# A change to a kernel

A Trainium2 kernel in Tile. Each change is traced through the code before it is run; then its result is given, and at the end why.

## The inputs

From the reference program:

~~~python
D_MODEL = 2048
BATCH = 1
SEQ = 512
DEPTH = 1
D_MIX = D_MODEL
NSA_HEADS = 16
NSA_KV_GROUPS = 4
NSA_REP = NSA_HEADS // NSA_KV_GROUPS
HEAD_DIM = 64
NSA_WIDTH = NSA_HEADS * HEAD_DIM
GMLP_WIDTH = D_MIX - NSA_WIDTH
GMLP_GROUPS = 8
GMLP_GROUP_DIM = GMLP_WIDTH // GMLP_GROUPS
GMLP_CHUNK = 128
CMP_BLOCK = 32
CMP_STRIDE = 16
CMP_HIDDEN = 256
SEL_BLOCK = 64
SEL_TOPK = 16
WINDOW = 512
Q_BLOCK = 128
N_BRANCH = 3
Q_COLS = NSA_WIDTH
KV_COLS = NSA_KV_GROUPS * HEAD_DIM
GATE_COLS = NSA_HEADS * N_BRANCH
IN_COLS = Q_COLS + 6 * KV_COLS + GATE_COLS + 2 * GMLP_WIDTH
D_FF = 5632
CONV_WIDTH = 3
NORM_EPS = 1e-6
LN_EPS = 1e-5
NEG_BIG = -1e30
SEL_BIG = 1e9
kernel_name = "hybrid_nsa_gmlp_convffn"
_drawn_inputs = setup_inputs
def setup_inputs(seed: int = 0) -> dict:
    key = jax.random.key(seed)
    ks = jax.random.split(key, 18)
    f32 = jnp.float32
    nrm = lambda k, shape, s: jax.random.normal(k, shape, f32) * s
    return {
        "x": nrm(ks[0], (BATCH, SEQ, D_MODEL), 1.0),
        "attn_norm_w": 1.0 + nrm(ks[1], (D_MODEL,), 0.02),
        "w_in": nrm(ks[2], (D_MODEL, IN_COLS), D_MODEL ** -0.5),
        "q_norm_w": 1.0 + nrm(ks[3], (HEAD_DIM,), 0.02),
        "k_norm_w": 1.0 + nrm(ks[4], (N_BRANCH, HEAD_DIM), 0.02),
        "cmp_pos": nrm(ks[5], (2, CMP_BLOCK, HEAD_DIM), 0.1),
        "cmp_w1": nrm(ks[6], (2, CMP_BLOCK * HEAD_DIM, CMP_HIDDEN), (CMP_BLOCK * HEAD_DIM) ** -0.5),
        "cmp_w2": nrm(ks[7], (2, CMP_HIDDEN, HEAD_DIM), CMP_HIDDEN ** -0.5),
        "gmlp_ln_w": 1.0 + nrm(ks[8], (GMLP_WIDTH,), 0.02),
        "gmlp_ln_b": nrm(ks[9], (GMLP_WIDTH,), 0.02),
        "spatial_w": nrm(ks[10], (GMLP_GROUPS, GMLP_CHUNK, GMLP_CHUNK), 0.5 * GMLP_CHUNK ** -0.5),
        "spatial_b": 1.0 + nrm(ks[11], (GMLP_GROUPS, GMLP_CHUNK), 0.1),
        "w_out": nrm(ks[12], (D_MIX, D_MODEL), D_MIX ** -0.5),
        "ffn_norm_w": 1.0 + nrm(ks[13], (D_MODEL,), 0.02),
        "w_up": nrm(ks[14], (D_MODEL, 2 * D_FF), D_MODEL ** -0.5),
        "conv_w": nrm(ks[15], (CONV_WIDTH, 2 * D_FF), CONV_WIDTH ** -0.5),
        "conv_b": nrm(ks[16], (2 * D_FF,), 0.02),
        "w_down": nrm(ks[17], (D_FF, D_MODEL), D_FF ** -0.5),
    }
def setup_inputs(seed=0):
    import zlib
    import numpy as np
    out = dict(_drawn_inputs(seed))
    spreads = {}
    factors = {'attn_norm_w': 4.316,
     'q_norm_w': 8.0,
     'k_norm_w': 8.0,
     'gmlp_ln_w': 8.0,
     'gmlp_ln_b': 8.0,
     'ffn_norm_w': 4.065,
     'conv_b': 4.262}
    for name, (base, spread) in spreads.items():
        noise = np.random.default_rng([zlib.crc32(name.encode()), seed]).standard_normal(out[name].shape)
        drawn = base * np.exp(spread * noise) if base else spread * noise
        out[name] = jnp.asarray(drawn.astype(out[name].dtype))
    for name, factor in factors.items():
        out[name] = (out[name] * factor).astype(out[name].dtype)
    return out
~~~

## The kernel

This version passes the check below. Parts that the changes do not touch are left out, as marked.

~~~python
from contextlib import ExitStack
import numpy as np
import concourse.bass as bass
import concourse.tile as tile
from concourse import mybir
from concourse.masks import make_identity
from concourse._compat import with_exitstack
F32 = mybir.dt.float32
F32R = mybir.dt.float32r
I32 = mybir.dt.int32
AF = mybir.ActivationFunctionType
ALU = mybir.AluOpType
PSUM = bass.MemoryType.PSUM
DRAM = bass.MemoryType.DRAM
P = 128
T = 512
D = 2048
KT = D // P
NH, NG, R, DH = 16, 4, 4, 64
NCMP, CS, CB = 31, 16, 32
FF = 5632
FT = FF // P
NEG = -1e34
FLOOR = -1e31
SLOPES = np.power(2.0, -8.0 * np.arange(1, NH + 1) / NH).astype(np.float32)
S1, S2, S3 = 368, 320, 384
FILL = (1, 4, 2, 1)
CHUNKS = (12, 12, 10, 10)
@with_exitstack
def layer(ctx: ExitStack, tc: tile.TileContext, xT, xtok, anw, fnw, w_kc, w_zv, w_zu, w_s1, w_s2, w_s3,
          w_q, cw1, cw2, cpos, qnw, knw, lnw, lnb, spw, spb, woa, wob, wu, wd, cv, dtab, ctab, out):
    nc = tc.nc
    V, A, G, TE = nc.vector, nc.scalar, nc.gpsimd, nc.tensor
    def pool(name, bufs=1, side=None, **kw):
        return tc.tile_pool(name=name, bufs=bufs, side=side, reuse_waits="tile", **kw)
    const = ctx.enter_context(pool("const"))
    ctx_b = ExitStack()
    ctx_g = ExitStack()
    acst = ctx_b.enter_context(pool("acst", side="right"))
    ident = const.tile([P, P], F32, name="ident")
    make_identity(nc, ident)
    ones = const.tile([P, 1], F32, name="ones")
    V.memset(ones, 1.0)
    anw_s = acst.tile([P, KT], F32, name="anw_s")
    nc.sync.dma_start(anw_s, anw)
    warm = const.tile([P, 1], F32, name="warm")
    A.activation(warm, ones, AF.Gelu_apprx_tanh)
    fnw_s = const.tile([P, KT], F32, name="fnw_s")
    G.dma_start(fnw_s, fnw)
    cv_s = const.tile([P, 2 * FT, 4], F32, name="cv_s")
    G.dma_start(cv_s, cv)
    qnw_s = acst.tile([P, NH, DH], F32, name="qnw_s")
    G.dma_start(qnw_s[:, 0], qnw.to_broadcast([P, DH]))
    for h in range(NH - 1, -1, -1):
        G.tensor_scalar(qnw_s[:, h], qnw_s[:, 0], float(np.float32(DH ** -0.5 / float(SLOPES[h]))), None, op0=ALU.mult)
    dist = acst.tile([P, T], F32, name="dist")
    G.dma_start(dist, dtab)
    cdist = acst.tile([P, 4, 32], F32, name="cdist")
    G.dma_start(cdist, ctab)
    knw_s = acst.tile([P, 3, DH], F32, name="knw_s")
    for i in range(3):
        G.dma_start(knw_s[:, i], knw[i:i + 1].to_broadcast([P, DH]))
    cpos_s = acst.tile([P, 2, 16], F32, name="cpos_s")
    G.dma_start(cpos_s, cpos)
    gates = acst.tile([P, 4, 48], F32, name="gates")
    rstd = const.tile([P, 4], F32, name="rstd")
    rrow = const.tile([P, T], F32, name="rrow")
    small = ctx.enter_context(pool("small", 2))
    def rsqrt(dst, x):
        n = x.free_size() if hasattr(x, "free_size") else x.shape[-1]
        t = small.tile([P, 32], F32, tag="nt", name="nt")[:, :n]
        ti = small.tile([P, 32], I32, tag="nti", name="nti")[:, :n]
        y = small.tile([P, 32], F32, tag="ny", name="ny")[:, :n]
        V.tensor_scalar(ti, x.bitcast(I32), 1, None, op0=ALU.logical_shift_right)
        V.tensor_scalar(y.bitcast(I32), ti, -1.0, float(0x5F3759DF), op0=ALU.mult, op1=ALU.add)
        for i in range(3):
            V.tensor_tensor(t, x, y, op=ALU.mult)
            V.tensor_tensor(t, t, y, op=ALU.mult)
            V.tensor_scalar(t, t, -0.5, 1.5, op0=ALU.mult, op1=ALU.add)
            V.tensor_tensor(y if i < 2 else dst, y, t, op=ALU.mult)
    def mean_rsqrt(dst, ss, n, eps):
        m = small.tile([P, 32], F32, tag="nm", name="nm")[:, :ss.shape[-1]]
        V.tensor_scalar(m, ss, 1.0 / n, eps, op0=ALU.mult, op1=ALU.add)
        rsqrt(dst, m)
    wraw = ctx.enter_context(pool("wraw", 3))
    wsp = ctx.enter_context(pool("wsp", 3))
    chunks = []
    for j in range(8):
# ... lines 89 to 121 left out
    def load_next(parts=1):
        if len(raws) < len(chunks):
            ap, n = chunks[len(raws)]
            t = wraw.tile([P, 1024], F32, tag="wraw", name="wraw")[:, :n]
            for i in range(parts):
                s = slice(n * i // parts, n * (i + 1) // parts)
                nc.sync.dma_start(t[:, s], ap[:, s])
            raws.append((t, n))
    def split_part(t, n, hi, lo, j, parts, eng):
        s = slice(n * j // parts, n * (j + 1) // parts)
        A.copy(hi[:, s], t[:, s])
        eng.tensor_tensor(lo[:, s], t[:, s], hi[:, s].bitcast(F32), op=ALU.subtract)
    def split_next(parts=0):
        i = len(splits)
        if i < len(chunks):
# ... lines 137 to 139 left out
            hi = wsp.tile([P, 1024], F32R, tag="whi", name="whi")[:, :n]
            lo = wsp.tile([P, 1024], F32R, tag="wlo", name="wlo")[:, :n]
            if not parts:
                parts = 2 if i == 0 else 1
                for j in range(parts):
                    split_part(t, n, hi, lo, j, parts, V)
            splits.append((hi, lo))
            return t, n, hi, lo
    def next_w():
        i = st["i"]
        st["i"] += 1
        while len(splits) < min(i + 2, len(chunks)):
            split_next()
        return splits[i]
    pend = []
    def later(n, fn, *a):
        pend.append([n, fn, a])
    def tick():
        for e in list(pend):
            e[0] -= 1
            if e[0] <= 0:
                pend.remove(e)
                e[1](*e[2])
    def mm3(o, ah, al, bh, bl, start, stop):
        TE.matmul(o, ah, bh, start=start, stop=False)
        TE.matmul(o, ah, bl, start=False, stop=False)
        TE.matmul(o, al, bh, start=False, stop=stop)
    def panel_fm(banks, hs, nk, hook=None):
        for j in range(nk // 2):
            hi, lo = next_w()
            for c in range(4):
                for k in range(2):
                    kt = 2 * j + k
                    w = slice(k * 512 + c * 128, k * 512 + c * 128 + 128)
                    mm3(banks[c], hi[:, w], lo[:, w], hs[kt][0], hs[kt][1], kt == 0, kt == nk - 1)
            if hook:
                hook(j)
            tick()
    def panel_tm(banks, hs, n, hook=None):
        for j in range(8):
            hi, lo = next_w()
            for t in range(4):
                s = slice(t * 128, t * 128 + 128)
                for k in range(2):
                    kt = 2 * j + k
                    w = slice(k * n, k * n + n)
                    o = banks[t][:, :n]
                    TE.matmul(o, hs[kt][0][:, s], hi[:, w], start=kt == 0, stop=False)
                    TE.matmul(o, hs[kt][0][:, s], lo[:, w], start=False, stop=False)
                    TE.matmul(o, hs[kt][1][:, s], hi[:, w], start=False, stop=kt == 15)
            if hook:
                hook(j)
            tick()
    def split(dh, dl, x, eng=None):
        A.copy(dh, x)
        (eng or V).tensor_tensor(dl, x, dh.bitcast(F32), op=ALU.subtract)
    KC = [acst.tile([P, P], F32R, name=f"kc{i}") for i in range(2)]
    VC = acst.tile([32, NG, P], F32R, name="vc")
    dram = ctx.enter_context(pool("dram", space=DRAM))
    QD = [dram.tile([P, R * T], F32R, name=f"qd{g}") for g in range(NG)]
    KD = [dram.tile([P, NG, 4, 2, P], F32R, name=f"kd{i}") for i in range(2)]
    VD = [dram.tile([P, 1024], F32R, name=f"vd{g}") for g in range(NG)]
    AD = [dram.tile([P, 4, 4, P], F32R, name=f"ad{g}") for g in range(NG)]
    with pool("h") as hp, \
            pool("pan", space=PSUM) as pan, \
            pool("mis", 4, space=PSUM) as mis:
        def newpanel():
            return [pan.tile([P, T], F32, tag=f"pb{i}", name=f"pb{i}") for i in range(4)]
        def row_bcast():
            b = pan.tile([P, T], F32, tag="pb0", name="rowb")
            for t in range(4):
                TE.transpose(b[:, t * 128:(t + 1) * 128], rstd[:, t:t + 1].to_broadcast([P, P]), ident)
            A.copy(rrow, b)
        H = []
        for k in range(KT):
            H.append((hp.tile([P, T], F32R, name=f"hh{k}"), hp.tile([P, T], F32R, name=f"hl{k}")))
        gm = ExitStack()
        gm1 = gm.enter_context(pool("gm1"))
        v_s = gm1.tile([P, 4, 1024], F32, name="v_s")
        vsum = gm1.tile([P, 2, 4], F32, name="vsum")
        with pool("cmp") as cp, pool("xin", 3) as xin:
            banks = [mis.tile([P, T], F32, tag="misc", name=f"kv{i}") for i in range(4)]
            ssq = cp.tile([P, 4, 2], F32, name="ssq")
            def load_x(j):
                x2 = xin.tile([P, 2, T], F32, tag="x2", name="x2")
                for k in range(2):
                    nc.sync.dma_start(x2[:, k], xT[j, :, k * T:(k + 1) * T])
                    if j == 0 and k == 0:
                        load_next(2)
                if j == 0:
                    load_next()
                for k in range(2):
                    kt = 2 * j + k
                    A.activation(H[kt][0], x2[:, k], AF.Copy, scale=anw_s[:, kt:kt + 1])
                    V.scalar_tensor_tensor(H[kt][1], x2[:, k], anw_s[:, kt:kt + 1], H[kt][0].bitcast(F32),
                                           op0=ALU.mult, op1=ALU.subtract)
            def sumsq(i):
                t, hf = divmod(i, 2)
                xt = xin.tile([P, 1024], F32, tag="x2", name="xt")
                G.dma_start(xt, xtok[t * 128:(t + 1) * 128, hf * 1024:(hf + 1) * 1024])
                A.activation(xt, xt, AF.Square, accum_out=ssq[:, t, hf:hf + 1])
            load_x(0)
            load_x(1)
            def hook(j):
                if j + 2 < 8:
                    load_x(j + 2)
                if j == 0:
                    sumsq(7)
                if j < 7:
                    sumsq(j)
                if j == 7:
                    s4 = small.tile([P, 4], F32, name="s4")
                    V.tensor_tensor(s4, ssq[:, :, 0], ssq[:, :, 1], op=ALU.add)
                    mean_rsqrt(rstd, s4, D, 1e-6)
                    later(1, row_bcast)
            panel_fm(banks, H, KT, hook)
            BLK = [None, None]
            z = cp.tile([P, 16 * NG], F32, name="z")
            V.memset(z, 0.0)
            def blocks(v, banks):
                bh = cp.tile([P, 16, NG, 32], F32R, tag="bh", name="bh", bufs=2)
                bl = cp.tile([P, 16, NG, 32], F32R, tag="bl", name="bl", bufs=2)
                for b in (bh, bl):
                    V.tensor_copy(b[:, :, :, 31], z.rearrange("p (a b) -> p a b", a=16))
                for f in range(2):
                    raw = cp.tile([P, T], F32, tag="raw", name="raw", bufs=2)
                    V.tensor_tensor(raw, banks[2 * v + f], rrow, op=ALU.mult)
                    for gp in range(2):
                        g = 2 * f + gp
                        rg = cp.tile([P, T], F32, tag="rg", name="rg", bufs=2)
# ... lines 270 to 273 left out
                        bt = cp.tile([P, 2, 8, 31], F32, tag="bt", name="bt")
                        for i in range(2):
                            V.tensor_tensor(bt[:, i], rv[:, :, i:i + NCMP, 0],
                                            cpos_s[:, v, 8 * i:8 * i + 8].rearrange("p (l o) -> p l o", o=1)
                                            .to_broadcast([P, 8, NCMP]), op=ALU.add)
                        bt = bt.rearrange("p i l n -> p (i l) n")
                        A.copy(bh[:, :, g, :31], bt)
                        V.tensor_tensor(bl[:, :, g, :31], bt, bh[:, :, g, :31].bitcast(F32), op=ALU.subtract)
                BLK[v] = bh, bl
            for v in range(2):
                later(1 + v, blocks, v, banks)
            def compress(v):
                bh, bl = BLK[v]
                o = mis.tile([P, T], F32, tag="misc", name="co")[:, :256]
                for j in range(4):
                    hi, lo = next_w()
                    for k in range(4):
                        l2 = 4 * j + k
                        w = slice(k * 256, k * 256 + 256)
                        ah = bh[:, l2].rearrange("p g n -> p (g n)")
                        al = bl[:, l2].rearrange("p g n -> p (g n)")
                        TE.matmul(o, ah, hi[:, w], start=l2 == 0, stop=False)
                        TE.matmul(o, ah, lo[:, w], start=False, stop=False)
                        TE.matmul(o, al, hi[:, w], start=False, stop=l2 == 15)
                ge = cp.tile([P, 256], F32, tag="ge", name="ge", bufs=2)
                A.activation(ge, o, AF.Gelu_apprx_tanh)
                w2 = cp.tile([P, 2, DH], F32, tag="w2", name="w2")
                G.dma_start(w2, cw2[v].rearrange("p (k d) -> p k d", k=2))
                w2h = cp.tile([P, 2, DH], F32R, tag="w2h", name="w2h", bufs=2)
                w2l = cp.tile([P, 2, DH], F32R, tag="w2l", name="w2l", bufs=2)
                split(w2h, w2l, w2)
                later(1, compress2, v, ge, w2h, w2l)
            def compress2(v, ge, w2h, w2l):
                tb = mis.tile([P, T], F32, tag="misc", name="ct")
                for k in range(2):
                    TE.transpose(tb[:, k * 128:(k + 1) * 128], ge[:, k * 128:(k + 1) * 128], ident)
                gh = cp.tile([P, 256], F32R, tag="gh", name="gh")
                gl = cp.tile([P, 256], F32R, tag="gl", name="gl")
                split(gh, gl, tb[:, :256])
                later(1, compress3, v, gh, gl, w2h, w2l)
            def compress3(v, gh, gl, w2h, w2l):
                o2 = mis.tile([P, T], F32, tag="misc", name="co2")[:, :DH]
                for k in range(2):
                    s = slice(k * 128, k * 128 + 128)
                    TE.matmul(o2, gh[:, s], w2h[:, k], start=k == 0, stop=False)
                    TE.matmul(o2, gh[:, s], w2l[:, k], start=False, stop=False)
                    TE.matmul(o2, gl[:, s], w2h[:, k], start=False, stop=k == 1)
                if v == 0:
                    cs = small.tile([P, 1], F32, name="cs")
                    sq = cp.tile([P, DH], F32, tag="sq", name="sq")
                    A.activation(sq, o2, AF.Square, accum_out=cs)
                    cr = small.tile([P, 1], F32, name="cr")
                    mean_rsqrt(cr, cs, DH, 1e-6)
                    kd = cp.tile([P, 2, DH], F32, tag="kd", name="kd")
                    for i in range(2):
                        V.scalar_tensor_tensor(kd[:, i], o2, cr, knw_s[:, 0], op0=ALU.mult, op1=ALU.mult)
                    later(1, compress4, kd)
                else:
                    vt = cp.tile([P, P], F32R, tag="vt", name="vt")
                    split(vt[:, :DH], vt[:, DH:], o2)
                    for g in range(NG):
                        A.copy(VC[:, g], vt[g * 32:(g + 1) * 32].bitcast(F32))
            def compress4(kd):
                tk = mis.tile([P, T], F32, tag="misc", name="ctk")[:, :P]
                TE.transpose(tk, kd.rearrange("p a d -> p (a d)"), ident)
                split(KC[0], KC[1], tk)
            for p in range(2):
                banks = newpanel()
                panel_tm(banks, H, 512, lambda j: compress(p) if j == (5, 1)[p] else None)
                for t in range(4):
                    A.activation(v_s[:, t, p * 512:(p + 1) * 512], banks[t], AF.Gelu_apprx_tanh,
                                 scale=rstd[:, t:t + 1], accum_out=vsum[:, p, t:t + 1])
        bp = ctx_g.enter_context(pool("b", side="right"))
        BB = [[bp.tile([P, T], F32R, name=f"bb{f}_{i}") for i in range(2)] for f in range(8)]
        with pool("ln") as gp:
            lnw_s = gp.tile([P, 1024], F32, name="lnw_s")
            G.dma_start(lnw_s, lnw.to_broadcast([P, 1024]))
            lnb_s = gp.tile([P, 1024], F32, name="lnb_s")
            G.dma_start(lnb_s, lnb.to_broadcast([P, 1024]))
            mu = gp.tile([P, 4], F32, name="mu")
            nmu = gp.tile([P, 4], F32, name="nmu")
            vss = gp.tile([P, 4], F32, name="vss")
            vr = gp.tile([P, 4], F32, name="vr")
            V.tensor_tensor(mu, vsum[:, 0], vsum[:, 1], op=ALU.add)
            V.tensor_scalar(nmu, mu, -1.0 / 1024, None, op0=ALU.mult)
            V.tensor_scalar(mu, mu, 1.0 / 1024, None, op0=ALU.mult)
            for t in range(4):
                jk = gp.tile([P, 1024], F32, tag="jk", name="jk")
                A.activation(jk, v_s[:, t], AF.Square, bias=nmu[:, t:t + 1], accum_out=vss[:, t:t + 1])
            mean_rsqrt(vr, vss, 1024, 1e-5)
            for t in range(4):
                V.tensor_scalar(v_s[:, t], v_s[:, t], mu[:, t:t + 1], vr[:, t:t + 1], op0=ALU.subtract,
                                op1=ALU.mult)
                V.tensor_tensor(v_s[:, t], v_s[:, t], lnw_s, op=ALU.mult)
                V.tensor_tensor(v_s[:, t], v_s[:, t], lnb_s, op=ALU.add)
        with pool("gm2") as gp:
            spb_s = gp.tile([P, 8, P], F32, name="spb_s")
            G.dma_start(spb_s.rearrange("p g t -> p (g t)"), spb.to_broadcast([P, 1024]))
            wth = gp.tile([P, 8, P], F32R, name="wth")
            wtl = gp.tile([P, 8, P], F32R, name="wtl")
            for i in range(2):
                gs = slice(4 * i, 4 * i + 4)
                wt = gp.tile([P, 4, P], F32, tag="wt", name="wt")
# ... lines 377 to 380 left out
            vmix = gp.tile([P, 8, T], F32, name="vmix")
            def mix(g):
                vh = gp.tile([P, 4, P], F32R, tag="vh", name="vh", bufs=2)
                vl = gp.tile([P, 4, P], F32R, tag="vl", name="vl", bufs=2)
                split(vh, vl, v_s[:, :, g * 128:(g + 1) * 128])
                o = mis.tile([P, T], F32, tag="misc", name="mo")
                for n in range(4):
                    mm3(o[:, n * 128:(n + 1) * 128], vh[:, n], vl[:, n], wth[:, g], wtl[:, g], True, True)
                V.tensor_tensor(vmix[:, g].rearrange("p (n t) -> p n t", n=4), o.rearrange("p (n t) -> p n t", n=4),
                                spb_s[:, g:g + 1].to_broadcast([P, 4, P]), op=ALU.add)
            for p in range(2):
                banks = newpanel()
                def hook(j):
                    if p == 0 and j >= 4:
                        mix(2 * (j - 4))
                        mix(2 * (j - 4) + 1)
                panel_fm(banks, H, KT, hook)
                for c in range(4):
                    f = 4 * p + c
                    u = gp.tile([P, T], F32, tag="u", name="u", bufs=2)
# ... lines 401 to 405 left out
        def heads_norm(y, n, w):
            x, sq = y[:, :, 1], y[:, :, 0]
            ss = small.tile([P, 32], F32, tag="hss", name="hss")[:, :n]
            V.tensor_tensor(sq, x, x, op=ALU.mult)
            V.tensor_reduce(ss, sq, axis=mybir.AxisListType.X, op=ALU.add)
            r = small.tile([P, 32], F32, tag="hr", name="hr")[:, :n]
            mean_rsqrt(r, ss, DH, 1e-6)
            V.tensor_tensor(x, x, r.rearrange("p (n o) -> p n o", o=1).to_broadcast([P, n, DH]), op=ALU.mult)
            V.tensor_tensor(x, x, w, op=ALU.mult)
        def evac(tk, banks, n):
            ys = []
            for t in range(4):
                y = tk.tile([P, n, 2, DH], F32, tag="y", name="y", bufs=4)
                A.activation(y[:, :, 1], banks[t][:, :n * DH].rearrange("p (h d) -> p h d", d=DH), AF.Copy,
                             scale=rstd[:, t:t + 1])
                ys.append(y)
            return ys
        with pool("tokq") as tk:
            QT = [tk.tile([P, 4, T], F32R, name=f"qt{g}") for g in range(NG)]
            def queries(q, t, p):
                heads_norm(q, 8, qnw_s[:, p * 8:p * 8 + 8])
                A.copy(q[:, :, 0].bitcast(F32R), q[:, :, 1])
                V.tensor_tensor(q[:, :, 1], q[:, :, 1], q[:, :, 0], op=ALU.subtract)
            def queries_t(q, t, p):
                for gl in range(2):
                    o = mis.tile([P, T], F32, tag="misc", name="qo")
                    for r in range(R):
                        TE.transpose(o[:, r * 128:(r + 1) * 128], q[:, gl * 4 + r].rearrange("p a d -> p (a d)"),
                                     ident)
                    dst = QT[2 * p + gl][:, :, t * 128:(t + 1) * 128]
                    ov = o.rearrange("p (r c) -> p r c", r=R)
                    if gl:
                        A.copy(dst, ov)
                    else:
                        V.tensor_copy(dst, ov)
            def qsave(g):
                nc.sync.dma_start(QD[g].bitcast(F32), QT[g].rearrange("p r t -> p (r t)").bitcast(F32))
            for p in range(2):
                banks = newpanel()
                panel_tm(banks, H, 512)
                for t, y in enumerate(evac(tk, banks, 8)):
                    later(t + 1, queries, y, t, p)
                    later(t + 3, queries_t, y, t, p)
                for i in range(2):
                    later(7 + i, qsave, 2 * p + i)
            banks = newpanel()
            panel_tm(banks, H, S1)
        grp0 = ctx_g.enter_context(pool("grp0", side="right"))
        def group_tiles(pl):
            return (pl.tile([P, R, T], F32R, tag="qt", name="qt"),
                    [pl.tile([P, 4, 2, P], F32R, tag=f"k{i}", name=f"k{i}") for i in range(2)],
                    pl.tile([P, 4, 2, P], F32R, tag="vt", name="vt"))
        def load_q(g, t):
            G.dma_start(t[0].rearrange("p r t -> p (r t)"), QD[g])
        def load_k(g, t):
            for i in range(2):
                G.dma_start(t[1][i], KD[i][:, g])
        def load_v(g, t):
            G.dma_start(t[2].rearrange("p k b c -> p (k b c)"), VD[g])
        first = group_tiles(grp0)
        with pool("tok") as tk:
            VT = tk.tile([P, NG, 4, 2, P], F32R, name="vt")
            def vsplit(t, src, g0, n, br):
                dst = VT[:, g0:g0 + n, t, br]
                s = src.rearrange("p (g d) -> p g d", d=DH)
                A.activation(dst[:, :, :DH], s, AF.Copy, scale=rstd[:, t:t + 1])
                V.scalar_tensor_tensor(dst[:, :, DH:], s, rstd[:, t:t + 1], dst[:, :, :DH].bitcast(F32),
                                       op0=ALU.mult, op1=ALU.subtract)
            def keys(kd, t, br):
                heads_norm(kd, NG, knw_s[:, 1 + br:2 + br].to_broadcast([P, NG, DH]))
                A.copy(kd[:, :, 0], kd[:, :, 1])
            def keys_t(kd, t, br):
                o = mis.tile([P, T], F32, tag="misc", name="ko")
                for g in range(NG):
                    TE.transpose(o[:, g * 128:(g + 1) * 128], kd[:, g].rearrange("p a d -> p (a d)"), ident)
                kh, kl = [tk.tile([P, NG, P], F32R, tag=f"ks{i}", name=f"ks{i}", bufs=2) for i in range(2)]
                split(kh, kl, o.rearrange("p (g c) -> p g c", g=NG))
                G.dma_start(KD[0][:, :, t, br], kh)
                G.dma_start(KD[1][:, :, t, br], kl)
            for t, y in enumerate(evac(tk, banks, NG)):
                later(t + 1, keys, y, t, 0)
                later(t + 3, keys_t, y, t, 0)
            for t in range(4):
                A.activation(gates[:, t], banks[t][:, 256:304], AF.Copy, scale=rstd[:, t:t + 1])
                vsplit(t, banks[t][:, 304:368], 0, 1, 0)
            A.activation(gates, gates, AF.Tanh, scale=0.5)
            V.tensor_scalar(gates, gates, 0.5, 0.5, op0=ALU.mult, op1=ALU.add)
            banks = newpanel()
            panel_tm(banks, H, S2)
            for t, y in enumerate(evac(tk, banks, NG)):
                later(t + 1, keys, y, t, 1)
                later(t + 3, keys_t, y, t, 1)
            later(7, load_q, 0, first)
            later(7, load_k, 0, first)
            for t in range(4):
                vsplit(t, banks[t][:, 256:320], 1, 1, 0)
            banks = newpanel()
            panel_tm(banks, H, S3)
            for t in range(4):
                vsplit(t, banks[t][:, 0:128], 2, 2, 0)
                vsplit(t, banks[t][:, 128:384], 0, 4, 1)
            for g in range(NG):
                G.dma_start(VD[g], VT[:, g].rearrange("p k b c -> p (k b c)"))
                if g == 0:
                    load_v(0, first)
    res_p = ctx.enter_context(pool("res"))
    X1 = [res_p.tile([P, T], F32, name=f"x1_{f}") for f in range(KT)]
    with pool("att") as ap, pool("ps_s", 3, space=PSUM) as pss, pool("ps_t", 3, space=PSUM) as pst, \
            pool("ps_o", 1, space=PSUM) as pso, pool("ps_f", 1, space=PSUM) as psf:
        def load_group(g):
            t = group_tiles(ap if g % 2 else grp0)
            load_q(g, t)
            load_k(g, t)
            load_v(g, t)
            return t
        class Unit:
            def __init__(self, g, qb, grp):
                self.g, self.qb, self.grp = g, qb, grp
                self.nk = (qb + 1) * 128
                self.qs = slice(qb * 128, qb * 128 + 128)
            def start(self):
                qt = self.grp[0]
                self.mx = ap.tile([P, R, 4], F32, tag="mx", name="mx", bufs=2)
                self.sm = ap.tile([P, 3, R], F32, tag="sm", name="sm", bufs=2)
                self.mc = ap.tile([P, R], F32, tag="mc", name="mc", bufs=2)
                self.ps = ps = pss.tile([P, T], F32, tag="s", name="pc")[:, :128]
                for r in range(R):
                    for i in range(2):
                        TE.matmul(ps[:, r * 32:(r + 1) * 32], qt[:, r, self.qs], KC[i][:, g * 32:(g + 1) * 32],
                                  start=i == 0, stop=i == 1)
            def soft_c(self):
                g, qb, ps = self.g, self.qb, self.ps
                self.pc = pc = ap.tile([P, R, 32], F32, tag="pcs", name="pcs", bufs=2)
                for r in range(R):
                    V.tensor_tensor_reduce(out=pc[:, r], in0=ps[:, r * 32:(r + 1) * 32], in1=cdist[:, qb],
                                           scale=-float(SLOPES[g * 4 + r]), scalar=-FLOOR, op0=ALU.add, op1=ALU.min,
                                           accum_out=self.mc[:, r:r + 1])
                V.tensor_tensor(pc, self.mc.rearrange("p (r o) -> p r o", o=1).to_broadcast([P, R, 32]), pc,
                                op=ALU.subtract)
                A.activation(pc, pc, AF.Exp)
                V.tensor_reduce(self.sm[:, 0], pc, axis=mybir.AxisListType.X, op=ALU.add)
                self.pb = [ap.tile([P, R, T], F32, tag="pb", name="pb", bufs=4)[:, :, :self.nk] for _ in range(2)]
            def scores(self, r):
                qt, kt, vt = self.grp
                qb = self.qb
                self.s = []
                for b in range((qb + 2) // 2):
                    k0, k1 = 2 * b, min(2 * b + 2, qb + 1)
                    n = k1 - k0
                    s = pss.tile([P, T], F32, tag="s", name="s")[:, :n * 256]
                    for i in range(2):
                        TE.matmul(s, qt[:, r, self.qs], kt[i][:, k0:k1].rearrange("p k b c -> p (k b c)"),
                                  start=i == 0, stop=i == 1)
                    self.s.append(s.rearrange("p (k r c) -> p k r c", r=2, c=128))
            def soft(self, r):
                qb, pb = self.qb, self.pb
                nb = len(self.s)
                mx = self.mx[:, r]
                for b, sv in enumerate(self.s):
                    k0, k1 = 2 * b, min(2 * b + 2, qb + 1)
                    n = k1 - k0
                    c0 = T - self.nk + k0 * 128
                    for br in range(2):
                        V.tensor_tensor_reduce(
                            out=pb[br][:, r, k0 * 128:k1 * 128].rearrange("p (k c) -> p k c", c=128),
                            in0=sv[:, :, br], in1=dist[:, c0:c0 + n * 128].rearrange("p (k c) -> p k c", c=128),
                            scale=-float(SLOPES[self.g * 4 + r]), scalar=mx[:, 2 + br:3 + br] if b else 3e38,
                            op0=ALU.add, op1=ALU.min,
                            accum_out=mx[:, br:br + 1] if b == nb - 1 else mx[:, 2 + br:3 + br])
            def exp(self, r):
                pb, mx = self.pb, self.mx[:, r]
                for br in range(2):
                    A.activation(pb[br][:, r], pb[br][:, r], AF.Exp, bias=mx[:, br:br + 1], scale=-1.0,
                                 accum_out=self.sm[:, 1 + br, r:r + 1])
            def norm(self):
                g, qb, sm, pc = self.g, self.qb, self.sm, self.pc
# ... lines 582 to 587 left out
                for k in range(qb + 1):
                    for br in range(2):
                        t = self.pb[br][:, :, k * 128:(k + 1) * 128]
                        G.tensor_tensor(t, t, sm[:, 1 + br].rearrange("p (r o) -> p r o", o=1).to_broadcast([P, R, P]),
                                        op=ALU.mult)
                self.todo = [(32, [pc[:, r] for r in range(R)], VC[:, g])]
                for k in range(qb + 1):
                    for br in range(2):
                        self.todo.append((P, [self.pb[br][:, r, k * 128:(k + 1) * 128] for r in range(R)],
                                          self.grp[2][:, k, br]))
            def part(self, i):
                c = {3: (0, 1, 2, 3, 3), 5: (0, 1, 3, 4, 5), 7: (0, 1, 3, 5, 7), 9: (0, 1, 4, 7, 9)}[len(self.todo)]
                return range(c[i], c[i + 1])
            def flip(self, i):
                rows, srcs, vw = self.todo[i]
                pt = pst.tile([P, T], F32, tag="pt", name="pt")
                for r in range(R):
                    TE.transpose(pt[:rows, r * 128:(r + 1) * 128], srcs[r], ident)
                ph = ap.tile([P, T], F32R, tag="ph", name="ph", bufs=3)
                pl = ap.tile([P, T], F32R, tag="pl", name="pl", bufs=3)
                split(ph[:rows], pl[:rows], pt[:rows])
                self.todo[i] = rows, ph, pl, vw
            def values(self, i):
                rows, ph, pl, vw = self.todo[i]
                if i == 0:
                    self.o = pso.tile([P, T], F32, tag="o", name="o")
                TE.matmul(self.o, vw, ph[:rows], start=i == 0, stop=False)
                TE.matmul(self.o, vw, pl[:rows], start=False, stop=i == len(self.todo) - 1)
            def fold1(self):
                self.fo = ap.tile([P, T], F32, tag="fo", name="fo")
                A.copy(self.fo[64:128], self.o[64:128])
            def fold2(self):
                self.af = af = ap.tile([P, 2, P], F32, tag="af", name="af")
                ov = self.o.rearrange("p (f r c) -> p f r c", f=2, r=2)
                fv = self.fo.rearrange("p (f r c) -> p f r c", f=2, r=2)
                for r in range(2):
                    V.tensor_tensor(af[r * 64:(r + 1) * 64], ov[0:64, :, r], fv[64:128, :, r], op=ALU.add)
            def fold3(self):
                at = ap.tile([P, 4, P], F32R, tag="at", name="at", bufs=1)
                split(at[:, 0:2], at[:, 2:4], self.af)
                nc.sync.dma_start(AD[self.g][:, :, self.qb].bitcast(F32), at.bitcast(F32))
        def filler():
            for f in range(KT):
                nc.sync.dma_start(X1[f], xT[f // 2, :, (f % 2) * T:(f % 2 + 1) * T])
                bank = psf.tile([P, T], F32, tag="f", name="f")
                hi, lo = splits[st["i"]]
                st["i"] += 1
                nxt = split_next(2)
                for k in range(8):
                    if k in (1, 4):
                        split_part(*nxt, k // 4, 2, V if f == KT - 1 else G)
                    w = slice(k * 128, k * 128 + 128)
                    mm3(bank, hi[:, w], lo[:, w], BB[k][0], BB[k][1], k == 0, k == 7)
                    yield (X1[f], bank) if k == 7 else None
        fill = filler()
        def add(x):
            if x:
                V.tensor_tensor(x[0], x[1], x[0], op=ALU.add)
        def slot(u, r, n):
            cur = unit(u)
            old, part = (unit(u - 2), 3) if r == 0 else (unit(u - 1), r - 1)
            items = list(old.part(part)) if old else []
            for i in items[:2] if r != 1 else ():
                old.flip(i)
            done = unit(u - 2)
            if r == 1 and done:
                done.fold1()
            if cur:
                if r == 0:
                    cur.start()
                cur.scores(r)
            last = (cur, r - 1) if r else (unit(u - 1), 3)
            if last[0]:
                last[0].exp(last[1])
            x = None
            for _ in range(n):
                add(x)
                x = next(fill, None)
            if cur:
                if r == 0:
                    cur.soft_c()
                cur.soft(r)
            add(x)
            if r == 0 and unit(u - 1):
                unit(u - 1).norm()
# ... lines 673 to 676 left out
            if r == 1 and old:
                old.flip(0)
                return
            for i in items[2:]:
                old.flip(i)
# ... lines 682 to 685 left out
        def unit(u):
            return U[u] if 0 <= u < len(U) else None
        units = [(g, qb) for g in range(NG) for qb in range(4)]
        grps = [first] + [None] * 3
        U = []
        while len(splits) < st["i"] + 1:
            split_next()
        with tc.manual_schedule(engines={mybir.EngineType.SP, mybir.EngineType.PE, mybir.EngineType.DVE, mybir.EngineType.Activation}):
            for _ in range(8):
                add(next(fill))
            for u in range(len(units) + 2):
                if u < len(units):
# ... lines 698 to 706 left out
    sacc = ctx.enter_context(pool("sacc")).tile([P, T], F32, name="sacc")
    with pool("ps1", 2, space=PSUM) as pan:
        def newpanel():
            return [pan.tile([P, T], F32, tag=f"pb{i}", name=f"pb{i}") for i in range(4)]
        xw = ctx.enter_context(pool("xw"))
        XW = [[xw.tile([P, T], F32R, name=f"x{i}{k}") for i in "hl"] for k in range(KT)]
        def ffn_in(k):
            xh, xl = XW[k]
            A.activation(xh, X1[k], AF.Copy, scale=fnw_s[:, k:k + 1])
            V.scalar_tensor_tensor(xl, X1[k], fnw_s[:, k:k + 1], xh.bitcast(F32), op0=ALU.mult, op1=ALU.subtract)
        with ctx_b, pool("a", side="right") as apool, pool("sq", 2) as sp:
            CAT = []
            for g in range(NG):
                t = apool.tile([P, 4, T], F32R, name=f"a{g}")
# ... lines 721 to 723 left out
            for p in range(4):
                banks = newpanel()
                panel_fm(banks, CAT, 8)
                for c in range(4):
# ... lines 728 to 731 left out
                    else:
                        sq = sp.tile([P, T], F32, tag="sq", name="sq")
# ... lines 734 to 736 left out
        with pool("g", 12) as gpool, pool("cv") as cvp:
            def rstd2(j):
                if j == 4:
                    b = pan.tile([P, T], F32, tag="pb0", name="sb")
                    for t in range(4):
                        TE.matmul(b[:, t:t + 1], sacc[:, t * 128:(t + 1) * 128], ones, start=True, stop=True)
                    mean_rsqrt(rstd, b[:, :4], D, 1e-6)
                if j == 6:
                    b = pan.tile([P, T], F32, tag="pb0", name="sb2")
                    for t in range(4):
                        TE.transpose(b[:, t * 128:(t + 1) * 128], rstd[:, t:t + 1].to_broadcast([P, P]), ident)
                    A.copy(rrow, b)
            HN = [cvp.tile([P, 2 + T], F32, name=f"hn{i}") for i in range(4)]
# ... lines 750 to 752 left out
            for ci, c in enumerate(CHUNKS):
                GT = []
                for p in range(f0 // 2, (f0 + c) // 2):
                    banks = newpanel()
                    panel_fm(banks, XW, KT, rstd2 if p == 0 else None)
                    for i in range(2):
                        f = 2 * p + i
                        y = []
                        for half in range(2):
# ... lines 762 to 764 left out
                            a = cvp.tile([P, T], F32, tag="ya", name="ya", bufs=3)
# ... lines 766 to 771 left out
                        gh = gpool.tile([P, T], F32R, tag="gh", name="gh")
                        gl = gpool.tile([P, T], F32R, tag="gl", name="gl")
# ... lines 774 to 784 left out
def _distance_tables():
    d = np.arange(128)[:, None] + 384 - np.arange(T)[None, :]
    t = np.arange(T).reshape(4, 128, 1).transpose(1, 0, 2)
    n = np.arange(32)
    c = t - (n * CS + 15.5)
    ok = (n * CS + CB - 1 <= t) & (n < NCMP)
    return np.where(d >= 0, -d, NEG).astype(np.float32), np.where(ok, -c, NEG).astype(np.float32)
def _layout(i):
    def panels(w, n):
        k, m = w.shape
        return w.reshape(k // 256, 2, P, m // n, n).transpose(3, 0, 2, 1, 4).reshape(m // n, k // 256, P, 2 * n)
# ... lines 796 to 828 left out
_INS = ["xT", "xtok", "anw", "fnw", "w_kc", "w_zv", "w_zu", "w_s1", "w_s2", "w_s3", "w_q", "cw1", "cw2", "cpos",
        "qnw", "knw", "lnw", "lnb", "spw", "spb", "woa", "wob", "wu", "wd", "cv", "dtab", "ctab"]
def build(nc, shapes):
    args = [nc.dram_tensor(f"in_{n}_dram", shapes[n], F32, kind="ExternalInput").ap() for n in _INS]
    args.append(nc.dram_tensor("out_0_dram", (KT, P, T), F32, kind="ExternalOutput").ap())
    with tile.TileContext(nc) as tc:
        layer(tc, *args)
def kernel(**inputs):
    import concourse.bacc as _bacc
    from concourse.bass_utils import run_bass_kernel_spmd as _run
    nc = _bacc.Bacc("TRN2", target_bir_lowering=False, num_devices=1)
    z = {k: np.ascontiguousarray(v) for k, v in _layout(inputs).items()}
    build(nc, {k: v.shape for k, v in z.items()})
    r = _run(nc, [{f"in_{n}_dram": z[n] for n in _INS}], core_ids=[0])
    o = r.results[0]["out_0_dram"]
    return np.ascontiguousarray(o.reshape(D, T).T).reshape(1, T, D)
~~~

## The check

Each version is built for the chip and then run in the instruction-level simulator with its race detector on. The run must end, and the outputs must be finite and agree with the reference within bounds. A version can fail by a data race, a semaphore race, a deadlock, NaN or inf, wrong values, a read of memory that it has not written, or a refusal by the build. The simulator fills memory that was never written with NaN and refuses most reads of bytes that still belong to an earlier tile. Tile gives a tile its slot at its first write; tiles of one tag take their slots in the order in which the code first writes them, while other ready work may be reordered; a deadlock over slots is found when the kernel is built. The race detector takes semaphore waits and drains, with what follows from them, as order. Queue order serves between TensorE's matmuls and transposes, except in the row-tile case below; on another engine it does not order a compute instruction's write after an earlier compute instruction's read, whatever the distance. It also counts as data races, when nothing orders them, two engines on one PSUM bank and 32-partition quadrant, reads included; two matmuls from different row tiles of one tiling mode into one bank and quadrant; and two Pool instructions in which different Q7 cores both read or both write the same 16 partitions, the cores being counted from each operand's start partition. A wait on an engine's compute instruction covers its earlier compute instructions. Most reads of SBUF or PSUM bytes last written under another tensor's name are refused, padding included.

## Change 1, to the kernel above

~~~diff
--- before.py
+++ after.py
@@ -42,7 +42,7 @@
     ones = const.tile([P, 1], F32, name="ones")
     V.memset(ones, 1.0)
     anw_s = acst.tile([P, KT], F32, name="anw_s")
-    nc.sync.dma_start(anw_s, anw)
+    G.dma_start(anw_s, anw)
     warm = const.tile([P, 1], F32, name="warm")
     A.activation(warm, ones, AF.Gelu_apprx_tanh)
     fnw_s = const.tile([P, KT], F32, name="fnw_s")
@@ -196,7 +196,7 @@
     KC = [acst.tile([P, P], F32R, name=f"kc{i}") for i in range(2)]
     VC = acst.tile([32, NG, P], F32R, name="vc")
     dram = ctx.enter_context(pool("dram", space=DRAM))
-    QD = [dram.tile([P, R * T], F32R, name=f"qd{g}") for g in range(NG)]
+    QD = [dram.tile([P, R, T], F32R, name=f"qd{g}") for g in range(NG)]
     KD = [dram.tile([P, NG, 4, 2, P], F32R, name=f"kd{i}") for i in range(2)]
     VD = [dram.tile([P, 1024], F32R, name=f"vd{g}") for g in range(NG)]
     AD = [dram.tile([P, 4, 4, P], F32R, name=f"ad{g}") for g in range(NG)]
@@ -235,7 +235,7 @@
                                            op0=ALU.mult, op1=ALU.subtract)
             def sumsq(i):
                 t, hf = divmod(i, 2)
-                xt = xin.tile([P, 1024], F32, tag="x2", name="xt")
+                xt = xin.tile([P, 1024], F32, tag="xt", name="xt", bufs=2)
                 G.dma_start(xt, xtok[t * 128:(t + 1) * 128, hf * 1024:(hf + 1) * 1024])
                 A.activation(xt, xt, AF.Square, accum_out=ssq[:, t, hf:hf + 1])
             load_x(0)
@@ -243,15 +243,7 @@
             def hook(j):
                 if j + 2 < 8:
                     load_x(j + 2)
-                if j == 0:
-                    sumsq(7)
-                if j < 7:
-                    sumsq(j)
-                if j == 7:
-                    s4 = small.tile([P, 4], F32, name="s4")
-                    V.tensor_tensor(s4, ssq[:, :, 0], ssq[:, :, 1], op=ALU.add)
-                    mean_rsqrt(rstd, s4, D, 1e-6)
-                    later(1, row_bcast)
+                sumsq(j)
             panel_fm(banks, H, KT, hook)
             BLK = [None, None]
             z = cp.tile([P, 16 * NG], F32, name="z")
@@ -280,6 +272,12 @@
                         A.copy(bh[:, :, g, :31], bt)
                         V.tensor_tensor(bl[:, :, g, :31], bt, bh[:, :, g, :31].bitcast(F32), op=ALU.subtract)
                 BLK[v] = bh, bl
+            def stat():
+                s4 = small.tile([P, 4], F32, name="s4")
+                V.tensor_tensor(s4, ssq[:, :, 0], ssq[:, :, 1], op=ALU.add)
+                mean_rsqrt(rstd, s4, D, 1e-6)
+            stat()
+            later(1, row_bcast)
             for v in range(2):
                 later(1 + v, blocks, v, banks)
             def compress(v):
@@ -415,13 +413,26 @@
         def evac(tk, banks, n):
             ys = []
             for t in range(4):
-                y = tk.tile([P, n, 2, DH], F32, tag="y", name="y", bufs=4)
+                y = tk.tile([P, n, 2, DH], F32, tag="y", name="y", bufs=3)
                 A.activation(y[:, :, 1], banks[t][:, :n * DH].rearrange("p (h d) -> p h d", d=DH), AF.Copy,
                              scale=rstd[:, t:t + 1])
                 ys.append(y)
             return ys
+        grp0 = ctx_g.enter_context(pool("grp0", side="right"))
+        def group_tiles(pl):
+            return (pl.tile([P, R, T], F32R, tag="qt", name="qt"),
+                    [pl.tile([P, 4, 2, P], F32R, tag=f"k{i}", name=f"k{i}") for i in range(2)],
+                    pl.tile([P, 4, 2, P], F32R, tag="vt", name="vt"))
+        def load_q(g, t):
+            G.dma_start(t[0], QD[g])
+        def load_k(g, t):
+            for i in range(2):
+                G.dma_start(t[1][i], KD[i][:, g])
+        def load_v(g, t):
+            G.dma_start(t[2].rearrange("p k b c -> p (k b c)"), VD[g])
+        first = group_tiles(grp0)
         with pool("tokq") as tk:
-            QT = [tk.tile([P, 4, T], F32R, name=f"qt{g}") for g in range(NG)]
+            QT = [first[0]] + [tk.tile([P, 4, T], F32R, name=f"qt{g}") for g in range(1, NG)]
             def queries(q, t, p):
                 heads_norm(q, 8, qnw_s[:, p * 8:p * 8 + 8])
                 A.copy(q[:, :, 0].bitcast(F32R), q[:, :, 1])
@@ -438,36 +449,26 @@
                         A.copy(dst, ov)
                     else:
                         V.tensor_copy(dst, ov)
-            def qsave(g):
-                nc.sync.dma_start(QD[g].bitcast(F32), QT[g].rearrange("p r t -> p (r t)").bitcast(F32))
+                    if 2 * p + gl:
+                        nc.sync.dma_start(QD[2 * p + gl][:, :, t * 128:(t + 1) * 128].bitcast(F32), dst.bitcast(F32))
             for p in range(2):
                 banks = newpanel()
                 panel_tm(banks, H, 512)
                 for t, y in enumerate(evac(tk, banks, 8)):
                     later(t + 1, queries, y, t, p)
                     later(t + 3, queries_t, y, t, p)
-                for i in range(2):
-                    later(7 + i, qsave, 2 * p + i)
             banks = newpanel()
             panel_tm(banks, H, S1)
-        grp0 = ctx_g.enter_context(pool("grp0", side="right"))
-        def group_tiles(pl):
-            return (pl.tile([P, R, T], F32R, tag="qt", name="qt"),
-                    [pl.tile([P, 4, 2, P], F32R, tag=f"k{i}", name=f"k{i}") for i in range(2)],
-                    pl.tile([P, 4, 2, P], F32R, tag="vt", name="vt"))
-        def load_q(g, t):
-            G.dma_start(t[0].rearrange("p r t -> p (r t)"), QD[g])
-        def load_k(g, t):
-            for i in range(2):
-                G.dma_start(t[1][i], KD[i][:, g])
-        def load_v(g, t):
-            G.dma_start(t[2].rearrange("p k b c -> p (k b c)"), VD[g])
-        first = group_tiles(grp0)
         with pool("tok") as tk:
-            VT = tk.tile([P, NG, 4, 2, P], F32R, name="vt")
+            VT = tk.tile([P, NG - 1, 4, 2, P], F32R, name="vt")
             def vsplit(t, src, g0, n, br):
-                dst = VT[:, g0:g0 + n, t, br]
                 s = src.rearrange("p (g d) -> p g d", d=DH)
+                if g0 == 0:
+                    vsplit1(t, first[2][:, t, br:br + 1], s[:, :1])
+                    g0, n, s = 1, n - 1, s[:, 1:]
+                if n:
+                    vsplit1(t, VT[:, g0 - 1:g0 - 1 + n, t, br], s)
+            def vsplit1(t, dst, s):
                 A.activation(dst[:, :, :DH], s, AF.Copy, scale=rstd[:, t:t + 1])
                 V.scalar_tensor_tensor(dst[:, :, DH:], s, rstd[:, t:t + 1], dst[:, :, :DH].bitcast(F32),
                                        op0=ALU.mult, op1=ALU.subtract)
@@ -480,8 +481,9 @@
                     TE.transpose(o[:, g * 128:(g + 1) * 128], kd[:, g].rearrange("p a d -> p (a d)"), ident)
                 kh, kl = [tk.tile([P, NG, P], F32R, tag=f"ks{i}", name=f"ks{i}", bufs=2) for i in range(2)]
                 split(kh, kl, o.rearrange("p (g c) -> p g c", g=NG))
-                G.dma_start(KD[0][:, :, t, br], kh)
-                G.dma_start(KD[1][:, :, t, br], kl)
+                for i, k in enumerate((kh, kl)):
+                    G.dma_start(KD[i][:, 1:, t, br], k[:, 1:])
+                    G.tensor_copy(first[1][i][:, t, br], k[:, 0].bitcast(F32))
             for t, y in enumerate(evac(tk, banks, NG)):
                 later(t + 1, keys, y, t, 0)
                 later(t + 3, keys_t, y, t, 0)
@@ -495,8 +497,6 @@
             for t, y in enumerate(evac(tk, banks, NG)):
                 later(t + 1, keys, y, t, 1)
                 later(t + 3, keys_t, y, t, 1)
-            later(7, load_q, 0, first)
-            later(7, load_k, 0, first)
             for t in range(4):
                 vsplit(t, banks[t][:, 256:320], 1, 1, 0)
             banks = newpanel()
@@ -504,10 +504,8 @@
             for t in range(4):
                 vsplit(t, banks[t][:, 0:128], 2, 2, 0)
                 vsplit(t, banks[t][:, 128:384], 0, 4, 1)
-            for g in range(NG):
-                G.dma_start(VD[g], VT[:, g].rearrange("p k b c -> p (k b c)"))
-                if g == 0:
-                    load_v(0, first)
+            for g in range(1, NG):
+                G.dma_start(VD[g], VT[:, g - 1].rearrange("p k b c -> p (k b c)"))
     res_p = ctx.enter_context(pool("res"))
     X1 = [res_p.tile([P, T], F32, name=f"x1_{f}") for f in range(KT)]
     with pool("att") as ap, pool("ps_s", 3, space=PSUM) as pss, pool("ps_t", 3, space=PSUM) as pst, \
~~~

### Trace

1. Hunks in order.
   - `anw_s` is loaded from the Pool queue instead of SP.
   - `QD[g]` becomes `[P, R, T]`.
   - `sumsq` takes its own tag `xt`, two slots, in pool `xin`.
   - The hook runs `sumsq(j)` only. The statistics move to `stat()` after `panel_fm`, followed by `later(1, row_bcast)`.
   - `evac` gives tag `y` three slots.
   - `grp0`, its loaders and `first` move above `tokq`, and `QT[0]` becomes `first[0]`.
   - `qsave` becomes one store per `t` inside `queries_t`.
   - `VT` holds three groups; `vsplit` sends group 0 to `first[2]`.
   - `keys_t` stores groups 1 to 3 and copies group 0 into `first[1]` with Pool.
   - The group 0 reloads and the `VD[0]` store go.

2. `G.dma_start(anw_s, anw)`: same destination and same source. Its first reader is `A.activation(H[kt][0], ..., scale=anw_s[...])`, a dependency Tile tracks through the tile. The Trainium skill allows a plain DMA from the Pool queue. Nothing else changes here.

3. Does `sumsq` still cover all of `ssq`? The trips j = 0..7 give `divmod(j, 2)` = (0,0), (0,1), ..., (3,1): eight columns, each written once before `stat()` reads `ssq[:, :, 0]` and `ssq[:, :, 1]`. The data is complete.

4. Space while `cmp` and `xin` are open.
   - const 4128, small 1728, weights 36864, acst 11456, h 65536, gm1 16416: 136128 bytes.
   - The printed `cp` tiles come to about 51168, and `xin` is now 20480. The sum is about 207776 against about 208 KiB.
   - Lines 270 to 273 are left out, so a tile there is not counted. The printed tiles fit.

5. Space while `tokq` is open, with `grp0` now beside it.
   - const 4128 + small 1728 + weights 36864 + acst 11456 + b 32768 + grp0 20480 + h 65536 = 172960.
   - `QT` is 3 × 8192 = 24576 and `y` is 3 × 4096 = 12288, giving 209824. That leaves about 3000 bytes.
   - `gm1` must be closed by then. Its closing line is not printed, but with its 16416 bytes the old `tokq` (152480 + 49152) would also have exceeded the limit, so the passing version closes it.

6. When does `row_bcast` run now? In the old code `later(1, row_bcast)` was called in the hook at j = 7. `panel_fm` runs `hook(j)` and then `tick()`, so the count went 1 → 0 at once and `rowb` was written before the next `newpanel()`. In the new code the call follows `panel_fm`, whose last tick has passed. The next tick is in `panel_tm(banks, H, 512, ...)` for p = 0, after trip j = 0.

7. What does that do to tag `pb0`? `row_bcast` takes `pan.tile([P, T], F32, tag="pb0", name="rowb")`, and `pan` is `pool("pan", space=PSUM)` with one slot per tag.
   - `banks = newpanel()` for p = 0 makes another `pb0` tile, whose first write is `TE.matmul(o, hs[kt][0]..., start=kt == 0, ...)` at j = 0, t = 0.
   - Code order of first writes in `pb0` is therefore panel `banks[0]`, then `rowb`. Before the change it was `rowb`, then the panel.
   - Tiles of one tag are first written in that order, so `rowb` gets the bank only once panel p = 0 has released it. That means all trips j = 0..7 into `banks[0]`, then the Gelu read into `v_s`.

8. Is that only a delay? The consumers of `rrow` decide it.
   - `A.copy(rrow, b)` follows the `rowb` transposes. `blocks(0)` runs in the same tick, after `row_bcast` because it was appended later, and reads `rrow` in `V.tensor_tensor(raw, banks[2 * v + f], rrow, op=ALU.mult)`.
   - `blocks(0)` fills the `bh`, `bl` used by `compress(0)`.
   - The panel calls `compress(p) if j == (5, 1)[p]`, so `compress(0)` sits inside panel p = 0 after j = 5 and before j = 6 and j = 7. Its matmuls use `ah = bh[:, l2]`.
   - So the matmuls of `compress(0)` wait for `rrow`, hence for panel p = 0 to end.

9. Could trips j = 6 and 7 be scheduled ahead of `compress(0)`, since other ready work may be reordered? Their matmuls need weights from `next_w()`.
   - Count the `whi` tiles in this panel, with w0 for j = 0: j = 0..5 take w0..w5, `compress(0)` takes w6..w9, j = 6 takes w10 and j = 7 takes w11.
   - `wsp` is `pool("wsp", 3)`. First writes of `whi` and `wlo` go in code order, so w10 can be written only when w7 is released.
   - w7 is the second chunk of `compress(0)`, released after its matmuls `TE.matmul(o, ah, hi[:, w], ...)`. Even w9, the last compress chunk, needs w6 released.
   - The contents of `chunks` are partly left out, but the slot order follows from the `next_w()` calls, which are printed.

10. The cycle, closed: `compress(0)` waits for `bh`; `bh` for `rrow`; `rrow` for `rowb`; `rowb` for the `pb0` slot; `pb0` for trips j = 6, 7 and the Gelu; those trips for w10, w11; w10 for w7's release; w7 for the matmuls of `compress(0)`. No tile in the ring has a spare slot, and no reordering breaks a ring made of data and slot order.

11. The remaining places. Does `y` with three slots block? In `evac` the fourth `y` waits for the first, released by its `queries_t` transposes. These need `y0`, `ident` and a `misc` bank, not `banks[3]` of the next panel. The panel matmuls held back on `pb3` are not on that path, and the scheduler may place the transposes before them. The same holds for `keys_t`.

12. Group 0 routing. `vsplit(t, ..., 0, 4, 1)` writes `first[2][:, t, 1:2]`, then `VT[:, 0:3, t, 1]` from `s[:, 1:]`; the call with n = 1 leaves n = 0. Calls with g0 = 1 and 2 land in VT rows 0 and 1..2, so `first[2]` and VT are complete. In `keys_t`, `first[1][i][:, t, br]` and `k[:, 0]` are both `[P, P]` in SBUF, legal for Pool. `KD[i]` and `VD` keep groups 1 to 3, and `QD[g]` is stored for g ≥ 1 in four slices of t. Lines 698 to 706, where groups are loaded, are left out.

13. Weighing. The shapes, the covered bytes and the space sums close. The slot ring of steps 7 to 10 holds on every schedule and appears while slots are assigned, before any simulated run. The forecast is a deadlock found at build.

Verdict before the run: it deadlocks (chance of passing: 4 in 100).

### Result

The version deadlocked.

~~~text
DeadlockException: Deadlock detected!
Tile rowb_580 (needed by I-581, InstMatmult from kernel.py::211) is waiting for a slot of tag 'pb0' of pool 'pan' (bufs=1); all of that tag's slots are held by pb0_546.
Tile whi_855 (needed by I-857, InstTensorCopy from kernel.py::132) is waiting for a slot of tag 'whi' (without tag= or offset=, a tile's tag is its name) of pool 'wsp' (bufs=3); all of that tag's slots are held by whi_788, whi_819, whi_837.
Tile wraw_904 (needed by I-905, InstDMACopy from kernel.py::128) is waiting for a slot of tag 'wraw' (without tag= or offset=, a tile's tag is its name) of pool 'wraw' (bufs=3); all of that tag's slots are held by wraw_835, wraw_853, wraw_871.
If the tiles on a line above must be live at the same time, raise bufs= for their tag or give some of them another tag.
  line 839, in kernel: build(nc, {k: v.shape for k, v in z.items()})
  line 832, in build: with tile.TileContext(nc) as tc:
~~~

## Trying a fix

Steps 6 to 10 found it: `rowb_580` queues behind `pb0_546`, the p = 0 panel, because `later(1, row_bcast)` follows the last tick of `panel_fm`. `whi_855` and `wraw_904` wait in the weight rings held up behind `compress(0)`. `row_bcast` must write before `newpanel()`.

~~~diff
--- before.py
+++ after.py
@@ -278,5 +278,5 @@
                 mean_rsqrt(rstd, s4, D, 1e-6)
             stat()
-            later(1, row_bcast)
+            row_bcast()
             for v in range(2):
                 later(1 + v, blocks, v, banks)
~~~

`rowb` becomes the first tile of `pb0` and needs only `rstd`, so `rrow` no longer depends on the panel and `compress(0)` can release its weights. No space is added. The risks left are the three `y` slots, whose release by `queries_t` or `keys_t` needs reordering past a blocked panel, and the group 0 copies on Pool. Neither shows a closed ring, so passing is likely. Chance of passing: 86 in 100.

The patched version passed the check.

The run confirms that `row_bcast()` ahead of `newpanel()` opens the ring, and the patched version, not run on a chip, passes with three `y` slots and the group 0 routing in place. The patch cures the fault for the check. The try said that `row_bcast` must write before `newpanel()`; what it must precede is the panel's first matmul into `banks[0]`, since `newpanel()` itself writes nothing. The patch gives up only the deferral: in `pb0` the panel's first write now follows `A.copy(rrow, b)`, the order before the change. No run tested the other hunks alone.

## Why change 1 failed

The rule that decides is slot order within a tag: `pan` keeps one slot per tag, and first writes follow the code, so a `pb0` tile written later waits for the release of the earlier one, even when that release depends on the later tile.

Before the change the hook at j = 7 queued `row_bcast` ahead of the tick of that same trip, so `rowb` was written before the panel's `banks[0]`.

On a chip. The build stops while the instructions are being ordered, so no program exists and nothing reaches a chip.

The trace in hindsight. Steps 6 to 10 decided it, and they hold: the missed tick, the order within `pb0`, and the weight ring that stops trips 6 and 7 from overtaking `compress(0)`.

Recounted: 207776 bytes in step 4, and 209824 in step 5 with about 3000 left; both hold. Steps 4, 9 and 12 touch left-out lines and say so; step 5 infers the unprinted close of `gm1`.

Step 11, `y` with three slots, was borne out by the build of the patched version, which keeps `bufs=3` and finds no deadlock there. The patched version also keeps the group 0 routing of step 12, which the simulator accepted.

To carry over. When a deferred call is moved past the loop whose last tick used to run it, find the tick that now runs it and check whether the tile it writes, in SBUF or PSUM, is now first written after earlier tiles that hold every slot of its tag and whose release depends on the call's own result.
